# Depthwise-convolution taps spread over the attention loop, with the PSUM banks redivided between scores and the convolution accumulator

A Trainium2 kernel in Tile, reviewed for correctness before it was run.

## The reference

~~~python
import jax, jax.numpy as jnp
from jax import lax
import numpy as np
D_MODEL = 1024
BATCH = 1
SEQ = 512
DEPTH = 1
N_HEADS = 16
HEAD_DIM = 64
N_KV = 4
GROUP = N_HEADS // N_KV
ROPE_DIM = HEAD_DIM // 4
ROPE_THETA = 500000.0
CMP_BLOCK = 32
CMP_STRIDE = 16
CMP_HIDDEN = 4 * HEAD_DIM
SEL_BLOCK = 64
SEL_TOPK = 16
WINDOW = 512
Q_BLOCK = 128
CONV_DIM = D_MODEL
CONV_WIDTH = 31
D_FF = ((8 * D_MODEL // 3 + 255) // 256) * 256
EPS = 1e-6
kernel_name = "hybrid_nsa_conformer_gated_block"
SPLIT_SIZES = [N_HEADS * HEAD_DIM] + [N_KV * HEAD_DIM] * 6 + [3 * N_HEADS, CONV_DIM, CONV_DIM, D_MODEL, D_MODEL]
IN_COLS = sum(SPLIT_SIZES)
def rms_norm(x, g):
    xf = x.astype(jnp.float32)
    y = xf * lax.rsqrt(jnp.mean(xf * xf, axis=-1, keepdims=True) + EPS)
    return (y * g.astype(jnp.float32)).astype(x.dtype)
def rope_tables(positions, dtype):
    inv = ROPE_THETA ** (-jnp.arange(0, ROPE_DIM, 2, dtype=jnp.float32) / ROPE_DIM)
    ang = positions.astype(jnp.float32)[..., None] * inv
    return jnp.cos(ang).astype(dtype), jnp.sin(ang).astype(dtype)
def apply_partial_rope(t, cos, sin):
    half = ROPE_DIM // 2
    c = cos[:, :, None, :]
    s = sin[:, :, None, :]
    t1 = t[..., :half]
    t2 = t[..., half:ROPE_DIM]
    return jnp.concatenate([t1 * c - t2 * s, t2 * c + t1 * s, t[..., ROPE_DIM:]], axis=-1)
def masked_softmax(s, mask):
    s = jnp.where(mask, s, -jnp.inf)
    m = jnp.max(s, axis=-1, keepdims=True)
    m = jnp.where(jnp.isfinite(m), m, 0.0)
    e = jnp.where(mask, jnp.exp(s - m), 0.0)
    d = jnp.sum(e, axis=-1, keepdims=True)
    return e / jnp.where(d > 0, d, 1.0)
def compress_blocks(t, pos_emb, w1, w2):
    B, G, S, Dh = t.shape
    chunks = t.reshape(B, G, S // CMP_STRIDE, CMP_STRIDE, Dh)
    blocks = jnp.concatenate([chunks[:, :, :-1], chunks[:, :, 1:]], axis=3)
    blocks = (blocks + pos_emb).reshape(B, G, -1, CMP_BLOCK * Dh)
    return jax.nn.silu(blocks @ w1) @ w2
def gather_sel_blocks(t, idx):
    B, G, S, Dh = t.shape
    Qn, K = idx.shape[2], idx.shape[3]
    tb = t.reshape(B, G, S // SEL_BLOCK, SEL_BLOCK * Dh)
    g = jax.vmap(jax.vmap(lambda a, i: a[i]))(tb, idx.reshape(B, G, Qn * K))
    return g.reshape(B, G, Qn, K * SEL_BLOCK, Dh)
def nsa_attention(q, k_c, v_c, k_s, v_s, k_w, v_w, gates):
    B, G, R, S, Dh = q.shape
    dt = q.dtype
    scale = HEAD_DIM ** -0.5
    n_cmp = k_c.shape[2]
    n_sel = S // SEL_BLOCK
    top_k = min(SEL_TOPK, n_sel)
    c_end = jnp.arange(n_cmp) * CMP_STRIDE + CMP_BLOCK - 1
    ks = jnp.arange(n_cmp)[:, None] * CMP_STRIDE
    bs = jnp.arange(n_sel)[None, :] * SEL_BLOCK
    overlap = (jnp.clip(jnp.minimum(ks + CMP_BLOCK, bs + SEL_BLOCK) - jnp.maximum(ks, bs), 0)
               .astype(jnp.float32) / CMP_STRIDE)
    k_w_pad = jnp.pad(k_w, ((0, 0), (0, 0), (WINDOW, 0), (0, 0)))
    v_w_pad = jnp.pad(v_w, ((0, 0), (0, 0), (WINDOW, 0), (0, 0)))
    sel_off = jnp.arange(SEL_BLOCK)
    j_all = jnp.arange(n_sel)
    def one_block(i):
        t0 = i * Q_BLOCK
        qb = lax.dynamic_slice_in_dim(q, t0, Q_BLOCK, axis=3)
        gb = lax.dynamic_slice_in_dim(gates, t0, Q_BLOCK, axis=3)
        tpos = t0 + jnp.arange(Q_BLOCK)
        s_c = jnp.einsum('bgrqd,bgnd->bgrqn', qb, k_c).astype(jnp.float32) * scale
        p_c = masked_softmax(s_c, c_end[None, :] <= tpos[:, None])
        o_c = jnp.einsum('bgrqn,bgnd->bgrqd', p_c.astype(dt), v_c)
        imp = jnp.einsum('bgrqn,nj->bgqj', p_c, overlap)
        qblk = tpos // SEL_BLOCK
        forced = (j_all[None, :] == 0) | (j_all[None, :] == qblk[:, None]) | (j_all[None, :] == qblk[:, None] - 1)
        causal = j_all[None, :] <= qblk[:, None]
        score = jnp.where(forced, jnp.inf, jnp.where(causal, imp, -jnp.inf))
        vals, idx = lax.top_k(score, top_k)
        ks_g = gather_sel_blocks(k_s, idx)
        vs_g = gather_sel_blocks(v_s, idx)
        tok = idx[..., None] * SEL_BLOCK + sel_off
        m_s = ((vals != -jnp.inf)[..., None] & (tok <= tpos[:, None, None])).reshape(B, G, Q_BLOCK, top_k * SEL_BLOCK)
        s_s = jnp.einsum('bgrqd,bgqkd->bgrqk', qb, ks_g).astype(jnp.float32) * scale
        p_s = masked_softmax(s_s, m_s[:, :, None])
        o_s = jnp.einsum('bgrqk,bgqkd->bgrqd', p_s.astype(dt), vs_g)
        kw = lax.dynamic_slice_in_dim(k_w_pad, t0, WINDOW + Q_BLOCK, axis=2)
        vw = lax.dynamic_slice_in_dim(v_w_pad, t0, WINDOW + Q_BLOCK, axis=2)
        kpos = t0 - WINDOW + jnp.arange(WINDOW + Q_BLOCK)
        m_w = (kpos[None, :] <= tpos[:, None]) & (kpos[None, :] > tpos[:, None] - WINDOW) & (kpos[None, :] >= 0)
        s_w = jnp.einsum('bgrqd,bgkd->bgrqk', qb, kw).astype(jnp.float32) * scale
        p_w = masked_softmax(s_w, m_w)
        o_w = jnp.einsum('bgrqk,bgkd->bgrqd', p_w.astype(dt), vw)
        return gb[..., 0:1] * o_c + gb[..., 1:2] * o_s + gb[..., 2:3] * o_w
    out = lax.map(one_block, jnp.arange(S // Q_BLOCK))
    return out.transpose(1, 0, 4, 2, 3, 5).reshape(B, S, G * R * Dh)
def conformer_conv(u_a, u_b, conv_w, conv_b, ln_g, ln_b, w_o, b_o):
    z = u_a * jax.nn.sigmoid(u_b)
    zp = jnp.pad(z, ((0, 0), (CONV_WIDTH - 1, 0), (0, 0)))
    z = lax.conv_general_dilated(zp, conv_w, window_strides=(1,), padding='VALID',
                                 dimension_numbers=('NWC', 'WIO', 'NWC'),
                                 feature_group_count=CONV_DIM) + conv_b
    zf = z.astype(jnp.float32)
    mu = jnp.mean(zf, axis=-1, keepdims=True)
    var = jnp.mean(jnp.square(zf - mu), axis=-1, keepdims=True)
    zn = ((zf - mu) * lax.rsqrt(var + EPS) * ln_g.astype(jnp.float32) + ln_b.astype(jnp.float32)).astype(z.dtype)
    return jax.nn.silu(zn) @ w_o + b_o
def setup_inputs(seed: int = 0) -> dict:
    key = jax.random.key(seed)
    ks = jax.random.split(key, 24)
    f32 = jnp.float32
    nrm = lambda k, shape, s: jax.random.normal(k, shape, f32) * s
    d = D_MODEL
    return {
        'x': jax.random.normal(ks[0], (BATCH, SEQ, d), f32),
        'positions': jnp.broadcast_to(jnp.arange(SEQ, dtype=jnp.int32), (BATCH, SEQ)),
        'norm_mix_g': 1.0 + nrm(ks[1], (d,), 0.01),
        'w_in': nrm(ks[2], (d, IN_COLS), d ** -0.5),
        'cmp_k_pos': nrm(ks[3], (CMP_BLOCK, HEAD_DIM), 0.02),
        'cmp_k_w1': nrm(ks[4], (CMP_BLOCK * HEAD_DIM, CMP_HIDDEN), (CMP_BLOCK * HEAD_DIM) ** -0.5),
        'cmp_k_w2': nrm(ks[5], (CMP_HIDDEN, HEAD_DIM), CMP_HIDDEN ** -0.5),
        'cmp_v_pos': nrm(ks[6], (CMP_BLOCK, HEAD_DIM), 0.02),
        'cmp_v_w1': nrm(ks[7], (CMP_BLOCK * HEAD_DIM, CMP_HIDDEN), (CMP_BLOCK * HEAD_DIM) ** -0.5),
        'cmp_v_w2': nrm(ks[8], (CMP_HIDDEN, HEAD_DIM), CMP_HIDDEN ** -0.5),
        'conv_w': nrm(ks[9], (CONV_WIDTH, 1, CONV_DIM), CONV_WIDTH ** -0.5),
        'conv_b': nrm(ks[10], (CONV_DIM,), 0.01),
        'conv_norm_g': 1.0 + nrm(ks[11], (CONV_DIM,), 0.01),
        'conv_norm_b': nrm(ks[12], (CONV_DIM,), 0.01),
        'w_conv_out': nrm(ks[13], (CONV_DIM, d), CONV_DIM ** -0.5),
        'b_conv_out': nrm(ks[14], (d,), 0.01),
        'w_out': nrm(ks[15], (d, d), d ** -0.5),
        'norm_ffn_g': 1.0 + nrm(ks[16], (d,), 0.01),
        'w_ffn_gate': nrm(ks[17], (d, D_FF), d ** -0.5),
        'w_ffn_up': nrm(ks[18], (d, D_FF), d ** -0.5),
        'w_ffn_down': nrm(ks[19], (D_FF, d), D_FF ** -0.5),
        'norm_final_g': 1.0 + nrm(ks[20], (d,), 0.01),
    }
def reference(x, positions, norm_mix_g, w_in, cmp_k_pos, cmp_k_w1, cmp_k_w2, cmp_v_pos, cmp_v_w1, cmp_v_w2,
              conv_w, conv_b, conv_norm_g, conv_norm_b, w_conv_out, b_conv_out, w_out,
              norm_ffn_g, w_ffn_gate, w_ffn_up, w_ffn_down, norm_final_g):
    B, S, _ = x.shape
    cos, sin = rope_tables(positions, x.dtype)
    split_idx = [int(v) for v in np.cumsum(SPLIT_SIZES)[:-1]]
    for _layer in range(DEPTH):
        h = rms_norm(x, norm_mix_g)
        parts = jnp.split(h @ w_in, split_idx, axis=-1)
        (q, kc, vc, ks_, vs_, kw, vw, g_nsa, u_a, u_b, g_attn, g_conv) = parts
        q = apply_partial_rope(q.reshape(B, S, N_HEADS, HEAD_DIM), cos, sin)
        q = q.reshape(B, S, N_KV, GROUP, HEAD_DIM).transpose(0, 2, 3, 1, 4)
        rk = lambda t: apply_partial_rope(t.reshape(B, S, N_KV, HEAD_DIM), cos, sin).transpose(0, 2, 1, 3)
        rv = lambda t: t.reshape(B, S, N_KV, HEAD_DIM).transpose(0, 2, 1, 3)
        k_c = compress_blocks(rk(kc), cmp_k_pos, cmp_k_w1, cmp_k_w2)
        v_c = compress_blocks(rv(vc), cmp_v_pos, cmp_v_w1, cmp_v_w2)
        gates = jax.nn.sigmoid(g_nsa).reshape(B, S, 3, N_KV, GROUP).transpose(0, 3, 4, 1, 2)
        attn = nsa_attention(q, k_c, v_c, rk(ks_), rv(vs_), rk(kw), rv(vw), gates)
        conv = conformer_conv(u_a, u_b, conv_w, conv_b, conv_norm_g, conv_norm_b, w_conv_out, b_conv_out)
        merged = jax.nn.sigmoid(g_attn) * attn + jax.nn.sigmoid(g_conv) * conv
        x = x + merged @ w_out
        h = rms_norm(x, norm_ffn_g)
        x = x + (jax.nn.silu(h @ w_ffn_gate) * (h @ w_ffn_up)) @ w_ffn_down
    return rms_norm(x, norm_final_g)
_first_inputs = setup_inputs
def setup_inputs(seed=0):
    import zlib
    import numpy as np
    out = dict(_first_inputs(seed))
    spreads = {}
    factors = {'norm_mix_g': 8.0,
     'cmp_k_pos': 8.0,
     'cmp_v_pos': 8.0,
     'conv_b': 8.0,
     'conv_norm_g': 8.0,
     'conv_norm_b': 8.0,
     'b_conv_out': 8.0,
     'norm_ffn_g': 8.0,
     'norm_final_g': 5.895}
    for name, (base, spread) in spreads.items():
        noise = np.random.default_rng([zlib.crc32(name.encode()), seed]).standard_normal(out[name].shape)
        drawn = base * np.exp(spread * noise) if base else spread * noise
        out[name] = __import__('jax').numpy.asarray(drawn.astype(out[name].dtype))
    for name, factor in factors.items():
        out[name] = (out[name] * factor).astype(out[name].dtype)
    return out
_narrow_inputs = setup_inputs
def setup_inputs(seed=0):
    out = dict(_narrow_inputs(seed))
    wider = {'cmp_v_pos': 7.01,
     'conv_b': 5.08,
     'conv_norm_g': 7.95,
     'conv_norm_b': 8.09,
     'b_conv_out': 5.78,
     'norm_ffn_g': 4.56,
     'norm_final_g': 6.64}
    for name, times in wider.items():
        mean = out[name].mean()
        out[name] = (mean + times * (out[name] - mean)).astype(out[name].dtype)
    return out
_drawn_inputs = setup_inputs
def setup_inputs(seed=0):
    import zlib
    import numpy as np
    out = dict(_drawn_inputs(seed))
    spreads = {}
    factors = {}
    for name, (base, spread) in spreads.items():
        noise = np.random.default_rng([zlib.crc32(name.encode()), seed]).standard_normal(out[name].shape)
        drawn = base * np.exp(spread * noise) if base else spread * noise
        out[name] = __import__('jax').numpy.asarray(drawn.astype(out[name].dtype))
    for name, factor in factors.items():
        out[name] = (out[name] * factor).astype(out[name].dtype)
    return out
~~~

## The kernel before

This version passed the check below.

Parts that the change does not touch are left out, as marked.

~~~python
import math
from contextlib import ExitStack
import concourse.bass as bass
import concourse.tile as tile
from concourse import mybir
from concourse._compat import with_exitstack
from concourse.masks import make_identity
F32 = mybir.dt.float32
F32R = mybir.dt.float32r
BF = mybir.dt.bfloat16
I32 = mybir.dt.int32
AF = mybir.ActivationFunctionType
OP = mybir.AluOpType
AX = mybir.AxisListType
PSUM = bass.MemoryType.PSUM
D = 1024
S = 512
KT = D // 128
NT = S // 128
DFF = 2816
FT = DFF // 128
TAPS = 31
NCMP = 32
THETA = 500000.0
EPS = 1e-6
NEG = -1e30
TWO_PI = 2.0 * math.pi
C_Q, C_KC, C_VC, C_KS, C_VS, C_KW, C_VW = 0, 1024, 1280, 1536, 1792, 2048, 2304
C_GN, C_UA, C_UB, C_GA, C_GC = 2560, 2608, 3632, 4656, 5680
@with_exitstack
def hybrid_block(
    ctx: ExitStack,
    tc: tile.TileContext,
    x, positions, norm_mix_g, w_in,
    cmp_k_pos, cmp_k_w1, cmp_k_w2, cmp_v_pos, cmp_v_w1, cmp_v_w2,
    conv_w, conv_b, conv_norm_g, conv_norm_b, w_conv_out, b_conv_out,
    w_out, norm_ffn_g, w_ffn_gate, w_ffn_up, w_ffn_down, norm_final_g,
    out,
):
    nc = tc.nc
    x2 = x.rearrange("b s d -> (b s) d")
    o2 = out.rearrange("b s d -> (b s) d")
    cp = ctx.enter_context(tc.tile_pool(name="const", bufs=1))
    wp = ctx.enter_context(tc.tile_pool(name="weights", bufs=6))
    rp = ctx.enter_context(tc.tile_pool(name="res", bufs=2, side="right"))
    apstack = ExitStack()
    ap = apstack.enter_context(tc.tile_pool(name="acts", bufs=16, side="right"))
    psum_a = ExitStack()
    ps = psum_a.enter_context(tc.tile_pool(name="ps", bufs=1, space=PSUM))
    bstack = ExitStack()
    bp = bstack.enter_context(tc.tile_pool(name="mid", bufs=8))
    kp = bstack.enter_context(tc.tile_pool(name="keys", bufs=4))
    astack = ExitStack()
    pa = astack.enter_context(tc.tile_pool(name="att", bufs=1))
    def acts(name, dt=F32):
        return ap.tile([128, S], dt, name=name, tag="A")
    def mid(name, tag="Z"):
        return bp.tile([128, 544 if tag == "Z" else S], F32, name=name, tag=tag)
    phase = {"early": True, "n": 0, "lo_dve": False, "fine": False}
    def dense(name):
        tag = "dense"
        if phase["early"] and phase["lo_dve"]:
            phase["n"] += 1
            tag = ("sc", "dense")[phase["n"] % 2]
        return ps.tile([128, 512], F32, name=name, tag=tag, bufs=2 if tag == "dense" else 3)
    def scp(name):
        return ps.tile([128, 512], F32, name=name, tag="sc", bufs=3)
    def trp(name):
        return ps.tile([128, 512], F32, name=name, tag="tr", bufs=2)
    idn = cp.tile([128, 128], F32, name="idn")
    make_identity(nc, idn)
    idb = cp.tile([128, 128], BF, name="idb")
    nc.vector.tensor_copy(idb, idn)
    ones = cp.tile([128, 128], F32, name="ones")
    nc.vector.memset(ones, 1.0 / D)
    half = cp.tile([128, 4], F32, name="half")
    nc.vector.memset(half, -0.5)
    epsc = cp.tile([128, 1], F32, name="epsc")
    nc.vector.memset(epsc, EPS)
    def rstd_of(ss, n):
        r = cp.tile([128, n], F32, name="rstd", tag="rstd", bufs=4)
        nc.vector.tensor_scalar(r, ss, 1.0 / D, EPS, op0=OP.mult, op1=OP.add)
        nc.gpsimd.tensor_tensor(r, r, half[:, :n], op=OP.pow)
        return r
    warm = cp.tile([128, 1], F32, name="warm")
    nc.scalar.activation(warm, epsc, AF.Square)
    hs = [pa.tile([128, 1056], F32, name=f"x{t}", tag="S4", bufs=4) for t in range(NT)]
    def load_x(t):
        nc.sync.dma_start(hs[t][:, :D], x2[t * 128:(t + 1) * 128, :])
    WG = 2
    def wload_raw(src, k0, nk, c0, ncol):
        pieces = []
        for a in range(0, nk, WG):
            n = min(WG, nk - a)
            raw = wp.tile([128, WG, 256], F32, name="wr", tag="wr", bufs=6)
            r0 = (k0 + a) * 128
            nc.sync.dma_start(raw[:, :n, :ncol],
                              src[r0:r0 + n * 128, c0:c0 + ncol].rearrange("(k p) n -> p k n", p=128))
            pieces.append((raw, n))
        return pieces
    def wload(src, k0, nk, c0, ncol, pieces=None, on_dve=None, tile=None):
        on_dve = phase["lo_dve"] if on_dve is None else on_dve
        eng = nc.vector if on_dve else nc.gpsimd
        tile = tile or (lambda name: wp.tile([128, WG, 256], F32R, name=name, tag=name))
        res = []
        for raw, n in pieces or wload_raw(src, k0, nk, c0, ncol):
            hi, lo = tile("wh"), tile("wl")
            st = n if phase["early"] else min(n, 2)
            for a in range(0, n, st):
                sl = slice(a, min(a + st, n))
# ... lines 111 to 114 left out
    def wload_wide(src, k, c0, ncol=512):
        wide = [wp.tile([128, WG, 256], dt, name=n, tag=n, bufs=6 if n == "wr" else None)
# ... lines 117 to 119 left out
        nc.scalar.copy(hi, raw)
        (nc.vector if phase["lo_dve"] else nc.gpsimd).tensor_sub(lo, raw, hi.bitcast(F32))
        return hi, lo
    load_x(0)
# ... lines 124 to 127 left out
    vst = pa.tile([48, 128], F32, name="vst", tag="pt", bufs=5)
    vecs = [norm_mix_g, conv_b, conv_norm_g, conv_norm_b, b_conv_out, norm_ffn_g]
    for i, v in enumerate(vecs):
        nc.scalar.dma_start(vst[8 * i:8 * i + 8, :], v.rearrange("(a p) -> a p", p=128))
    pv0 = trp("tvec")
    nc.tensor.transpose(pv0[:, :48], vst, idn[:48, :48])
    vec = cp.tile([128, 6, 8], F32, name="vec")
# ... lines 135 to 139 left out
    def norm_x(ts):
        rs = []
        for t in ts:
            ss = cp.tile([128, 1], F32, name="ss", tag="ss", bufs=4)
            sq = pa.tile([128, D], BF, name="xsq", tag="pt", bufs=5)
# ... lines 145 to 151 left out
    for th in range(2):
        if th == 0:
            scaled = norm_x((0, 1))
        else:
            with tc.issue_after(evac.ins):
                norm_x((2, 3))
        hsl = slice(256 * th, 256 * th + 256)
        for k in range(KT):
# ... lines 160 to 165 left out
            nc.vector.scalar_tensor_tensor(hT_lo[k][:, hsl], p[:, :256], g_mix[:, k:k + 1],
                                           hT_hi[k][:, hsl].bitcast(F32), op0=OP.mult, op1=OP.subtract)
            if th == 0 and k in (1, 4):
                with tc.issue_after(scaled):
                    ws0.append(wload(None, 0, 4, 0, 256, pieces=raw0[len(ws0)], on_dve=True))
    pst = cp.tile([4, 128], I32, name="pst")
    nc.sync.dma_start(pst, positions.rearrange("b (a p) -> (b a) p", p=128))
    cst = pa.tile([124, 2, 128], F32, name="cst", tag="pt", bufs=5)
# ... lines 174 to 179 left out
    def chan_g(src, c0, act_hi, act_lo, evac, ncol=256, halves=((0, S),), ws=None):
# ... lines 181 to 190 left out
        if fine:
            ws.append(wload(src, 0, 4, c0, ncol))
            yield 0
        p = [dense("pch") for _ in range(nm_)]
        for n0, n1 in halves:
            for kh in range(2):
                if not fine and not given and n0 == 0:
                    ws.append(wload(src, 4 * kh, 4, c0, ncol))
                for m in range(nm_):
                    if fine and m == 0 and kh == 0:
                        ws.append(wload(src, 4, 4, c0, ncol))
                    for kk in range(4):
                        part(p[m], m, kh, kk, n0, n1)
                        if fine and kk < 3:
                            yield 640
                    if kh and n1 == S:
                        evac(m, p[m])
                    if fine:
                        yield 640
                if not fine:
                    yield 0
    def tok_g(src, c0, act_hi, act_lo, evac, tts=(0, 1, 2, 3)):
        nu = len(tts) // 2
        ws = []
        def part(p, u, kh, j, kk):
# ... lines 216 to 219 left out
            mm3(p[:, 256 * j:256 * j + 256], act_hi[k][:, sl], act_lo[k][:, sl], wh, wl,
                k == 0 and j == 0, k == KT - 1)
        fine = phase["fine"]
        if fine:
            ws.append(wload(src, 0, 4, c0, 256))
            yield 0
        p = [dense("ptk") for _ in range(nu)]
        for kh in range(2):
            if not fine:
# ... lines 229 to 231 left out
            for u in range(nu):
                for j in range(2):
                    for kk in range(4):
                        part(p[u], u, kh, j, kk)
                        if fine and kk % 2 and (kk, j) != (3, 1):
                            yield 640
                if kh:
                    evac(tts[2 * u], p[u].rearrange("p (j c) -> p j c", j=2))
                if fine:
                    yield 640
            if not fine:
                yield 0
    def chan(*a, **k):
        for _ in chan_g(*a, **k):
# ... lines 246 to 252 left out
    cw = cp.tile([128, TAPS, 8], F32, name="cw")
    nc.vector.tensor_scalar(cw.rearrange("p a b -> p (a b)"), pc0[:, :248], 0.5, None, op0=OP.mult)
    psf = cp.tile([4, 128], F32, name="psf")
# ... lines 256 to 258 left out
    post = cp.tile([128, NT], F32, name="post")
    nc.vector.tensor_copy(post, pp0[:, :4])
    inv = cp.tile([128, 8], F32, name="inv")
    for i in range(8):
        nc.vector.memset(inv[:, i:i + 1], float(THETA ** (-(2.0 * i) / 16.0)))
    ang = cp.tile([128, NT, 8], F32, name="ang")
    nc.vector.tensor_tensor(ang, post[:, :, None].to_broadcast([128, NT, 8]),
                            inv[:, None, :].to_broadcast([128, NT, 8]), op=OP.mult)
    MAGIC = 12582912.0
    kq = cp.tile([128, NT, 8], F32, name="kq")
# ... lines 269 to 272 left out
    for bits in (7, 15, 24, None):
        if bits is None:
            part = rest
        else:
            q = 2.0 ** (bits - 3)
            part = math.floor(rest * q) / q if bits < 24 else math.floor(rest * 2.0 ** 23) / 2.0 ** 23
        rest -= part
        nc.vector.scalar_tensor_tensor(ang, kq, -part, ang, op0=OP.mult, op1=OP.add)
    nc.vector.tensor_scalar(ang, ang, 3.1415925, -3.1415925, op0=OP.min, op1=OP.max)
    mdiag = cp.tile([128, 288], BF, name="mdiag")
# ... lines 283 to 288 left out
    for i in range(NT):
        m = mdiag[:, 128:160] if i == 0 else cp.tile([128, NCMP], BF, name=f"mcmp{i}")
# ... lines 291 to 295 left out
    valid = cp.tile([128, 1], F32, name="valid")
    nc.gpsimd.memset(valid, 1.0)
    nc.gpsimd.affine_select(out=valid, in_=valid, pattern=[[0, 1]], compare_op=OP.is_ge, fill=0.0,
                            base=-31, channel_multiplier=1)
    zs = [mid("z") for _ in range(8)]
    z_done = [None]
    def ub_g(c, **kw):
        def ev(m, p):
            z = zs[2 * c + m]
            nc.vector.memset(z[:, 0:TAPS - 1], 0.0)
            z_done[0] = nc.scalar.activation(z[:, TAPS - 1:TAPS - 1 + S], p, AF.Tanh, scale=0.5).ins
        return chan_g(w_in, C_UB + 256 * c, hT_hi, hT_lo, ev, **kw)
    def ua_g(c):
        def ev(m, p):
            z = zs[2 * c + m][:, TAPS - 1:TAPS - 1 + S]
            nc.vector.scalar_tensor_tensor(z, z, 1.0, p, op0=OP.add, op1=OP.mult)
        return chan_g(w_in, C_UA + 256 * c, hT_hi, hT_lo, ev)
    def run_all(*gens):
        gens = list(gens)
        while gens:
            for g_ in list(gens):
                if next(g_, gens) is gens:
                    gens.remove(g_)
    run_all(ub_g(0, halves=((0, 256), (256, S)), ws=ws0))
    sn = cp.tile([128, NT, 8], F32, name="sn")
    cs = cp.tile([128, NT, 8], F32, name="cs")
# ... lines 322 to 326 left out
    cos2 = cp.tile([128, NT, 2, 8], F32, name="cos2")
    nc.vector.tensor_copy(cos2, cs[:, :, None, :].to_broadcast([128, NT, 2, 8]))
    nsn = cp.tile([128, NT, 8], F32, name="nsn")
    nc.vector.tensor_scalar(nsn, sn, -1.0, None, op0=OP.mult)
    rope = (cos2.rearrange("p t a b -> p t (a b)"), nsn, sn)
    run_all(ua_g(0))
    for c in range(1, 3):
        run_all(ub_g(c))
        run_all(ua_g(c))
    gate = cp.tile([128, NT, 48], F32, name="gate")
    def rope_rows(p, u, nh, dst):
# ... lines 338 to 340 left out
        A = pa.tile([128, 2, nh, 16], F32, name="ropeA", tag="ropeA", bufs=1)
        B = pa.tile([128, 2, nh, 16], F32, name="ropeB", tag="ropeB", bufs=1)
# ... lines 343 to 346 left out
    ktile = [kp.tile([128, 1056], F32R, name=f"kst{g}", tag="K") for g in range(4)]
    def key_blk(j, b):
        o = 544 + 128 * j if b else 128 * (3 - j)
        return slice(o, o + 128)
    def roped_tokens(c0, evT):
        tiles = []
        def ev(u, p):
            kd = pa.tile([128, 2, 4, 64], F32, name="kd", tag="pt", bufs=5)
# ... lines 355 to 358 left out
            tiles.append(kd)
        yield from tok_g(w_in, c0, hT_hi, hT_lo, ev)
        for gp in range(2):
            q = trp("tk")
# ... lines 363 to 366 left out
    def cmp_raw(c0, roped):
        raw = [pa.tile([128, S], F32, name="kcraw", tag="q", bufs=8) for _ in range(2)]
# ... lines 369 to 373 left out
        if roped:
            run_all(roped_tokens(c0, evT))
            return raw
        tiles = []
        def ev(u, p):
            kd = pa.tile([128, 2, 4, 64], F32, name="kd", tag="pt", bufs=5)
# ... lines 380 to 389 left out
    def cmp_prep(raw, pos, w2):
        pstg = pa.tile([16, 128], F32, name="pstg", tag="pstg", bufs=1)
# ... lines 392 to 394 left out
        pt = pa.tile([128, 16], F32, name="cpos", tag="cpos", bufs=1)
        nc.vector.tensor_copy(pt, pp[:, :16])
        w2t = pa.tile([128, 2, 64], F32, name="w2t", tag="w2t", bufs=1)
        nc.scalar.dma_start(w2t, w2.rearrange("(k p) n -> p k n", p=128))
        parts = []
        for ab in range(2):
            tmp = rp.tile([128, 1024], F32, name="kctmp", tag="qd")
            hi = pa.tile([128, 1056], F32R, name="kchi", tag="S4", bufs=4)
            lo = pa.tile([128, 1056], F32R, name="kclo", tag="S4", bufs=4)
# ... lines 404 to 414 left out
    def cmp_mlp(prep, w1, res):
        parts, w2t = prep
        hp = ps.tile([128, 512], F32, name="phid", tag="pv", bufs=1)
        for ab in range(2):
            hi, lo = parts[ab]
            for q4 in range(2):
                ws = wload(w1, 8 * ab + 4 * q4, 4, 0, 256)
                for kk in range(4):
                    j = 4 * q4 + kk
                    o = j + 8 * ab
                    mm3(hp[:, :256], hi[:, o:o + 1017:8], lo[:, o:o + 1017:8], *ws[kk],
                        ab == 0 and j == 0, ab == 1 and j == 7)
                yield
        hid = pa.tile([128, 256], F32, name="hid", tag="pt", bufs=5)
        nc.scalar.activation(hid, hp[:, :256], AF.Silu)
# ... lines 430 to 435 left out
    def fin_k(hid, w2t):
        tp = hid_T(hid)
        hT = pa.tile([128, 2, 128], F32, name="hTk", tag="pt", bufs=5)
# ... lines 439 to 446 left out
    vcmp = pa.tile([128, 4, 128], F32R, name="vcmp")
    nc.gpsimd.memset(vcmp.bitcast(F32), 0.0)
    def fin_v(hid, w2t):
        tp = hid_T(hid)
        hT = pa.tile([128, 2, 4, 2, 32], F32, name="hTv", tag="pt", bufs=5)
# ... lines 452 to 462 left out
    def keys(c0, b):
        def evT(gp, q):
            for gg in range(2):
                r = slice(64 * gg, 64 * gg + 64)
                r2 = slice(64 - 64 * gg, 128 - 64 * gg)
                K = ktile[2 * gp + gg]
                if b:
                    nc.scalar.copy(K[r, 544:1056], q[r, :])
                    nc.vector.tensor_sub(K[r2, 544:1056], q[r, :], K[r, 544:1056].bitcast(F32))
                else:
                    for j in range(NT):
                        js = slice(128 * j, 128 * j + 128)
# ... lines 475 to 478 left out
    def values(c0, b):
        vt = pa.tile([128, NT, 4, 2, 64], F32R, name=f"v{b}")
# ... lines 481 to 489 left out
    def values_gates(ev):
        n = 304
        p = [dense("pvg"), dense("pvg"), ps.tile([128, 512], F32, name="pvg", tag="pv", bufs=1), trp("pvg")]
# ... lines 493 to 496 left out
        for k in range(4):
            ws.append(wload_wide(w_in, k, C_VW, n))
            for t in range(NT):
                part(t, k)
        yield
        for k in range(4, KT):
            ws.append(wload_wide(w_in, k, C_VW, n))
# ... lines 504 to 509 left out
        nc.vector.tensor_scalar(gate[:, 0, 0:16], gate[:, 0, 0:16], valid, None, op0=OP.mult)
        yield
    def query_dense(g, qd):
        def ev(u, p):
            d = rp.tile([128, 2, 4, 2, 64], F32, name="qd", tag="qd")
# ... lines 515 to 525 left out
            A = pa.tile([128, 2, 4, 16], F32, name="ropeA", tag="ropeA", bufs=1)
            B = pa.tile([128, 2, 4, 16], F32, name="ropeB", tag="ropeB", bufs=1)
# ... lines 528 to 534 left out
    def query_split(qd, pr):
        res = []
        for h in (2 * pr, 2 * pr + 1):
# ... lines 538 to 541 left out
            hi = pa.tile([128, S], F32R, name="qhi", tag="q", bufs=8)
            lo = pa.tile([128, S], F32R, name="qlo", tag="q", bufs=8)
# ... lines 544 to 549 left out
    vals = []
    run_all(keys(C_KS, 0))
    prep_k = cmp_prep(raw_k, cmp_k_pos, cmp_k_w2)
    run_all(keys(C_KW, 1))
    hid_k, hid_v = [], []
    mk = cmp_mlp(prep_k, cmp_k_w1, hid_k)
    run_all(mk, values(C_VS, 0))
    prep_v = cmp_prep(raw_v, cmp_v_pos, cmp_v_w2)
    run_all(values(C_VW, 1))
    fin_k(*hid_k)
    qds = {0: []}
    mv = cmp_mlp(prep_v, cmp_v_w1, hid_v)
    run_all(mv, query_dense(0, qds[0]))
    pcs = []
    for j in range(2):
        t_ = pa.tile([128, 256], F32R, name=f"pc{j}")
# ... lines 566 to 568 left out
    def unit(g, qs, i, m, pr):
        tsl = slice(128 * i, 128 * i + 128)
        Dn = cp.tile([128, 3, 2], F32, name="Dn", tag="Dn", bufs=3)
# ... lines 572 to 577 left out
        elif i < 3:
            banks = [(s0, 544, [(sblk.start, sblk.stop, dg), (512, 544, mcmp[i])], [(1, s0, 512), (0, 512, 544)]),
                     (544, w1, [(wblk.start, wblk.stop, dg)], [(2, 544, w1)])]
        else:
            banks = [(0, 512, [(0, 128, dg)], [(1, 0, 512)]),
                     (544, 1056, [(wblk.start, wblk.stop, dg)], [(2, 544, 1056)]),
                     (512, 544, [(512, 544, mcmp[i])], [(0, 512, 544)])]
        for hh in range(2):
            qh, ql = qs[hh]
            K = ktile[g]
            nm = cp.tile([128, 3], F32, name="nm", tag="nm", bufs=4)
            P = pa.tile([128, 1056], F32, name="P", tag="S4", bufs=4)
            for (a, e, masks, branches) in banks:
                sc = scp("sc")
                nc.tensor.matmul(sc[:, :e - a], qh[:, tsl], K[:, a:e], start=True, stop=False)
                nc.tensor.matmul(sc[:, :e - a], ql[:, tsl], K[:, a:e], start=False, stop=False)
                for mi, (ma_, me, mt) in enumerate(masks):
                    nc.tensor.matmul(sc[:, ma_ - a:me - a], idb, mt, start=False, stop=(mi == len(masks) - 1))
                for (b, ba, be) in branches:
                    nc.vector.tensor_reduce(out=nm[:, b:b + 1], in_=sc[:, ba - a:be - a], axis=AX.X, op=OP.max,
                                            negate=True)
                for (b, ba, be) in branches:
                    nc.scalar.activation(P[:, ba:be], sc[:, ba - a:be - a], AF.Exp, bias=nm[:, b:b + 1],
                                         accum_out=Dn[:, b, hh:hh + 1])
                if (a, e) == banks[-1][:2]:
                    Ps.append(P)
                if (hh, a, e) != (1,) + banks[-1][:2]:
                    yield
        R = cp.tile([128, 3, 2], F32, name="R", tag="R", bufs=3)
        nc.vector.reciprocal(R.rearrange("p a b -> p (a b)"), Dn.rearrange("p a b -> p (a b)"))
# ... lines 608 to 610 left out
        for hh in range(2):
            P = Ps[hh]
            for (b, ba, be) in ((1, s0, 512), (2, 544, w1), (0, 512, 544)):
                nc.vector.tensor_scalar(P[:, ba:be], P[:, ba:be], R[:, b, hh:hh + 1], None, op0=OP.mult)
        yield "scored"
        pv = ps.tile([128, 256], F32, name="pv", tag="pv", bufs=1)
        def spread(j):
# ... lines 618 to 621 left out
            ph = pa.tile([128, S], F32R, name="pth", tag="pt", bufs=5)
            pl = pa.tile([128, S], F32R, name="ptl", tag="pt", bufs=5)
# ... lines 624 to 627 left out
            t4 = trp("tPc")
            for hh in range(2):
                nc.tensor.transpose(t4[:32, 128 * hh:128 * hh + 128], Ps[hh][:, 512:544], idn)
            pc = pcs[cnt[0] % 2]
            cnt[0] += 1
            nc.scalar.copy(pc[0:32, :], t4[:32, :256])
            nc.vector.tensor_sub(pc[32:64, :], t4[:32, :256], pc[0:32, :].bitcast(F32))
            return pc
        pp = spread(0)
        yield
        for j in range(i + 1):
            ph, pl = pp
            pp = spread(j + 1) if j < i else spread_c()
            for b in range(2):
                lh = vals[b][:, j, g].rearrange("p a d -> p (a d)")
                nc.tensor.matmul(pv, lh, ph[:, 256 * b:256 * b + 256], start=(j == 0 and b == 0), stop=False)
                nc.tensor.matmul(pv, lh, pl[:, 256 * b:256 * b + 256], start=False, stop=False)
            yield
        pc = pp
        nc.tensor.matmul(pv, vcmp[:, g, :], pc, start=False, stop=True)
        att = pa.tile([128, 128], F32, name="att", tag="att", bufs=2)
        tmp = pa.tile([64, 256], F32, name="pvt", tag="pvt", bufs=1)
        nc.scalar.copy(tmp, pv[64:128, :])
        for hh in range(2):
            nc.vector.tensor_add(att[64 * hh:64 * hh + 64, :], pv[0:64, 128 * hh:128 * hh + 128],
                                 tmp[:, 128 * hh:128 * hh + 128])
        if 8 * g + 4 * pr + i >= 16:
            nc.vector.scalar_tensor_tensor(m[:, tsl], m[:, tsl], 1.0, att, op0=OP.add, op1=OP.mult)
        else:
            nc.gpsimd.tensor_mul(m[:, tsl], m[:, tsl], att)
            nc.gpsimd.tensor_add(m[:, tsl], m[:, tsl], att)
    def tanh_tiles(c0, dst):
        def ev(m, p):
            nc.scalar.activation(dst[m], p, AF.Tanh, scale=0.5)
        return chan_g(w_in, c0, hT_hi, hT_lo, ev)
    cts = [None] * 8
    def conv_pair(c0, step=TAPS):
        for c in (c0, c0 + 1):
            cts[c] = mid(f"ct{c}", "C")
        acc = [scp("cacc") for _ in range(2)] if c0 < 6 else cts[6:8]
        for j in range(TAPS):
            if j and j % step == 0:
                yield
            for c in (c0, c0 + 1):
                z, a = zs[c], acc[c - c0]
                if j == 0:
                    nc.scalar.activation(a, z[:, 0:S], AF.Identity, scale=cw[:, 0, c:c + 1], bias=cb[:, c:c + 1])
                else:
                    nc.vector.scalar_tensor_tensor(cts[c] if j == TAPS - 1 else a, z[:, j:j + S], cw[:, j, c:c + 1],
                                                   a, op0=OP.mult, op1=OP.add)
    norm = {}
    stages = [14, 16, 17, 20, 21]
    def conv_norm(stage):
        cc = [c[:, :S] for c in cts]
        if stage == 0:
            acc = pa.tile([128, S], F32, name="acc", tag="acc", bufs=1)
            nc.gpsimd.tensor_add(acc, cc[0], cc[1])
            for c in range(2, 8):
                nc.gpsimd.tensor_add(acc, acc, cc[c])
            norm["sum"] = acc
        elif stage == 1:
            p = trp("pstat")
            nc.tensor.matmul(p, ones, norm["sum"], start=True, stop=True)
            mean = pa.tile([128, S], F32, name="mean", tag="acc", bufs=1)
            nc.scalar.copy(mean, p)
            for c in range(8):
                nc.vector.tensor_sub(cc[c], cc[c], mean)
        elif stage == 2:
            acc = pa.tile([128, S], F32, name="acc2", tag="acc", bufs=1)
            nc.scalar.activation(acc, cc[0], AF.Square)
            for c in range(1, 8):
                sq = pa.tile([128, S], F32, name="sq", tag="pt", bufs=5)
                nc.scalar.activation(sq, cc[c], AF.Square)
                nc.gpsimd.tensor_add(acc, acc, sq)
            norm["sum"] = acc
        elif stage == 3:
            p = trp("pvar")
            nc.tensor.matmul(p, ones, norm["sum"], start=True, stop=True)
            rs = pa.tile([128, S], F32, name="rs", tag="acc", bufs=1)
            nc.scalar.activation(rs, p, AF.Sqrt, bias=epsc)
            nc.vector.reciprocal(rs, rs)
            norm["rs"] = rs
        elif stage == 4:
            for c in range(8):
                nc.vector.tensor_mul(cc[c], cc[c], norm["rs"])
            for c in range(8):
                nc.scalar.activation(cc[c], cc[c], AF.Silu, scale=lng[:, c:c + 1], bias=lnb[:, c:c + 1])
# ... lines 715 to 723 left out
    def gc_key():
        kt_ = kp.tile([128, 1056], F32, name="gc", tag="K")
# ... lines 726 to 730 left out
    def y_split():
        for c in range(8):
            cc = cts[c][:, :S]
            hi, lo = acts(f"yh{c}", F32R), acts(f"yl{c}", F32R)
            nc.scalar.copy(hi, cc)
# ... lines 736 to 738 left out
    def conv_out_g(c):
        def ev(m, p):
            ch = 2 * c + m
            cv = cts[ch][:, :S]
            nc.vector.scalar_tensor_tensor(cv, p, bco[:, ch:ch + 1], gcs[ch], op0=OP.add, op1=OP.mult)
        return chan_g(w_conv_out, 256 * c, y_hi, y_lo, ev)
    m_hi, m_lo = [None] * 8, [None] * 8
    def merge(ch, halves=(0, 1)):
        if m_hi[ch] is None:
            m_hi[ch], m_lo[ch] = acts(f"mhi{ch}", F32R), acts(f"mlo{ch}", F32R)
        sl = slice(256 * halves[0], 256 * halves[-1] + 256)
        cv = cts[ch][:, sl]
        nc.vector.tensor_add(cv, cv, ma[ch][:, sl])
        nc.scalar.copy(m_hi[ch][:, sl], cv)
        nc.vector.tensor_sub(m_lo[ch][:, sl], cv, m_hi[ch][:, sl].bitcast(F32))
    x1 = [None] * NT
    def load_x1(t, pool, tag):
        x1[t] = pool.tile([128, D], F32, name=f"x1_{t}", tag=tag, bufs=2)
        nc.sync.dma_start(x1[t], x2[t * 128:(t + 1) * 128, :])
    def w_out_g(th, c):
        fine = phase["fine"]
        ws = [wload_wide(w_out, k, 512 * c) for k in range(4)]
        yield 0
        p = [dense("ptk") for _ in range(2)]
        for kh in range(2):
            if kh == 0:
                ws += [wload_wide(w_out, k, 512 * c) for k in range(4, KT)]
            for j in range(2):
                t = 2 * th + j
                sl = slice(128 * t, 128 * t + 128)
                for kk in range(4):
                    k = 4 * kh + kk
                    mm3(p[j], m_hi[k][:, sl], m_lo[k][:, sl], *ws[k], k == 0, k == KT - 1)
                    if fine and (kk, kh) != (3, 1):
                        yield 640
                if kh:
                    xs = x1[t][:, 512 * c:512 * c + 512]
                    nc.vector.scalar_tensor_tensor(xs, p[j], 0.5, xs, op0=OP.mult, op1=OP.add)
                    if fine:
                        yield 640
    gts = {}
    run_all(conv_pair(0))
    run_all(ga_g(0))
    qs = {(0, 0): query_split(qds[0], 0)}
    fin_v(*hid_v)
    qs[0, 1] = query_split(qds[0], 1)
    run_all(conv_pair(2), conv_pair(4))
    last_conv = None
    work = []
    debt = [0.0]
    def fill(ns):
        debt[0] += ns
        while work and debt[0] > 0:
            c = next(work[0], None)
            if c is None:
                work.pop(0)
            elif c:
                debt[0] -= c
    def fill_until(gen):
        while gen in work:
            c = next(work[0], None)
            if c is None:
                work.pop(0)
            elif c:
                debt[0] -= c
    def mixed(a, na, b, nb):
        steps = [((2 * k + 1) * nb, a) for k in range(na)] + [((2 * k + 1) * na, b) for k in range(nb)]
        return [g_ for _, g_ in sorted(steps, key=lambda s: s[0])]
    phase["fine"] = True
    pend = iter(())
    need = []
    for n in range(32):
        g, pr, i = n // 8, n // 4 % 2, n % 4
        if n % 8 == 0:
            for g_ in need:
                fill_until(g_)
            if g < 3:
                qds[g + 1] = []
                need = [query_dense(g + 1, qds[g + 1]), ga_g(g + 1)]
                work += ([ub_g(3), ua_g(3)] if g == 0 else []) + need
            if g == 0:
                gx = bp.tile([128, 1024], F32, name="gx", tag="gx", bufs=1)
                work.append(gc_g([gx[:, 0:512], gx[:, 512:1024]]))
            else:
                work.append(gc_key())
            if g:
                qs[g, 0] = query_split(qds[g], 0)
        if i == 0:
            ma.append(gts[g][pr])
        cur = unit(g, qs[g, pr], i, ma[-1], pr)
        na, nc_ = (2, 4, 4, 6)[i], ((n - 1) % 4 + 3 if n else 0)
        f = 520 if n < 24 else 800
        for gen in mixed(cur, na, pend, nc_):
            next(gen, None)
            fill(f)
        pend = cur
        if n == 24:
            fill_until(work[-1] if work else None)
            y_split()
            work += [conv_out_g(c) for c in range(4)]
        if n == 25:
            qs[3, 1] = query_split(qds[3], 1)
            for t in range(2):
                load_x1(t, rp, "qd")
        elif g and n % 8 == 1:
            qs[g, 1] = query_split(qds[g], 1)
        if n == 29:
            while work:
                fill_until(work[-1])
            for ch in range(7):
                merge(ch)
        if n == 30:
            merge(7, (0,))
            phase["lo_dve"] = True
            work += [w_out_g(0, c) for c in range(2)]
        if n >= 6:
            if n == 6:
                last_conv = conv_pair(6, 4)
            next(last_conv, None)
        if n in stages:
            conv_norm(stages.index(n))
    for _ in pend:
        fill(800)
    while work:
        fill_until(work[-1])
    phase["fine"] = False
    merge(7, (1,))
    astack.close()
    bstack.close()
    phase["lo_dve"] = True
    phase["early"] = True
    hp = ctx.enter_context(tc.tile_pool(name="hid", bufs=16))
    for t in range(2, NT):
        load_x1(t, hp, "x1")
    h2_hi = [hp.tile([128, S], F32R, name=f"h2hi{k}", tag="H") for k in range(KT)]
    h2_lo = [hp.tile([128, S], F32R, name=f"h2lo{k}", tag="H") for k in range(KT)]
    def h2_norm(th, hh):
        for t, h in zip((2 * th, 2 * th + 1), hh):
            ss = cp.tile([128, 1], F32, name="ss", tag="ss", bufs=4)
            nc.scalar.activation(h, x1[t], AF.Square, accum_out=ss)
            r = rstd_of(ss, 1)
            nc.vector.tensor_scalar(h, x1[t], r, None, op0=OP.mult)
    def h2_T(th, hh):
        for k in range(KT):
            p = trp("th2")
            for j in range(2):
                nc.tensor.transpose(p[:, 128 * j:128 * j + 128], hh[j][:, 128 * k:128 * k + 128], idn)
            sl = slice(256 * th, 256 * th + 256)
            nc.scalar.activation(h2_hi[k][:, sl], p[:, :256], AF.Copy, scale=g_ffn[:, k:k + 1])
            nc.vector.scalar_tensor_tensor(h2_lo[k][:, sl], p[:, :256], g_ffn[:, k:k + 1],
                                           h2_hi[k][:, sl].bitcast(F32), op0=OP.mult, op1=OP.subtract)
    hh = [hp.tile([128, D], F32, name="h2", tag="h2", bufs=2) for j in range(2)]
    h2_norm(0, hh)
    run_all(w_out_g(1, 0))
    h2_T(0, hh)
    run_all(w_out_g(1, 1))
    apstack.close()
    fp = ctx.enter_context(tc.tile_pool(name="ffn", bufs=1))
    a_hi = [fp.tile([128, S], F32R, name=f"ahi{f}") for f in range(FT)]
    a_lo = [fp.tile([128, S], F32R, name=f"alo{f}") for f in range(FT)]
    hh = [hp.tile([128, D], F32, name="h2", tag="h2", bufs=2) for j in range(2)]
    h2_norm(1, hh)
    gfin = fp.tile([128, D], F32, name="gfin")
    nc.gpsimd.dma_start(gfin, norm_final_g[None, :].to_broadcast([128, D]))
    def ffn_chunk(c, n0, n1):
        sgs = []
        def ev_g(m, p):
            s_ = fp.tile([128, S], F32, name="sil", tag="sil", bufs=3)
# ... lines 907 to 914 left out
        for src, ev in ((w_ffn_gate, ev_g), (w_ffn_up, ev_u)):
            p = [dense("pf") for _ in range(2)]
            for kh in range(2):
                ws = wload(src, 4 * kh, 4, 256 * c, 256)
# ... lines 919 to 931 left out
    sums = fp.tile([128, NT, 3], F32, name="sums")
    def out_piece(t, j, c0, c1, o):
        xs = x1[t][:, c0:c1]
        nc.vector.tensor_add(xs, o, xs)
        sq = fp.tile([128, 512], BF, name="sqf", tag="sqf", bufs=2)
        nc.scalar.activation(sq[:, :c1 - c0], xs, AF.Square, accum_out=sums[:, t, j:j + 1])
    pd = [dense("pd") for _ in range(NT)]
    for k in range(FT):
        wh, wl = wload_wide(w_ffn_down, k, 0)
# ... lines 941 to 943 left out
    for t in range(NT):
        out_piece(t, 0, 0, 512, pd[t])
    pd = [dense("pd") for _ in range(2)]
    for k0 in range(0, FT, 4):
        nk = min(4, FT - k0)
        ws = wload(w_ffn_down, k0, nk, 512, 256)
        for t in range(NT):
            o = pd[t // 2][:, 256 * (t % 2):256 * (t % 2) + 256]
            sl = slice(128 * t, 128 * t + 128)
            for kk in range(nk):
                k = k0 + kk
                mm3(o, a_hi[k][:, sl], a_lo[k][:, sl], *ws[kk],
                    k == 0 and t % 2 == 0, k == FT - 1)
    for t in range(NT):
        out_piece(t, 1, 512, 768, pd[t // 2][:, 256 * (t % 2):256 * (t % 2) + 256])
    nw = 6 * WG
    wk = wload(w_ffn_down, 0, nw, 768, 256)
    for k0 in range(nw, FT, WG):
        wk += wload(w_ffn_down, k0, min(WG, FT - k0), 768, 256, tile=lambda name: hp.tile(
            [128, S], F32R, name=name, tag="H").rearrange("p (k n) -> p k n", k=2))
    s01 = fp.tile([128, NT], F32, name="s01")
# ... lines 965 to 968 left out
    for t in range(NT):
        o = dense("pd")[:, :256]
        sl = slice(128 * t, 128 * t + 128)
        for k in range(FT):
            mm3(o, a_hi[k][:, sl], a_lo[k][:, sl], wk[k][0], wk[k][1], k == 0, k == FT - 1)
        out_piece(t, 2, 768, 1024, o)
        r = cp.tile([128, 1], F32, name="rstd", tag="rstd", bufs=4)
# ... lines 976 to 985 left out
_INS = ['x', 'positions', 'norm_mix_g', 'w_in', 'cmp_k_pos', 'cmp_k_w1', 'cmp_k_w2', 'cmp_v_pos', 'cmp_v_w1',
        'cmp_v_w2', 'conv_w', 'conv_b', 'conv_norm_g', 'conv_norm_b', 'w_conv_out', 'b_conv_out', 'w_out',
        'norm_ffn_g', 'w_ffn_gate', 'w_ffn_up', 'w_ffn_down', 'norm_final_g']
_OUTS = [((1, 512, 1024), 'float32')]
def kernel(**inputs):
    import numpy as _np
    import concourse.bacc as _bacc
    from concourse.bass_utils import run_bass_kernel_spmd as _run
    nc = _bacc.Bacc("TRN2", target_bir_lowering=False, num_devices=1)
    arrays, args = {}, []
    for name in _INS:
        a = _np.ascontiguousarray(_np.asarray(inputs[name]))
        arrays[f"in_{name}_dram"] = a
        args.append(nc.dram_tensor(f"in_{name}_dram", a.shape, mybir.dt.from_np(a.dtype), kind="ExternalInput").ap())
    for i, (shape, dtype) in enumerate(_OUTS):
        dt = mybir.dt.from_np(_np.dtype(dtype))
        args.append(nc.dram_tensor(f"out_{i}_dram", shape, dt, kind="ExternalOutput").ap())
# ... lines 1003 to 1007 left out
~~~

## The change

The depthwise convolution is recast as a generator that issues one tap at a time. Channel groups 4 to 7 can then run in the gaps of the attention units rather than as a block before the loop and in bursts from unit 6 on. One PSUM bank moves from the score tag to a dedicated accumulator tag `cv`, so a long-lived accumulation does not hold a score slot. Groups 0 to 3 still finish before the loop, and the other four are chained and advanced once per step of the interleaved score and value work.

~~~diff
--- before.py
+++ after.py
@@ -1,4 +1,5 @@
+import itertools
 import math
 from contextlib import ExitStack
 import concourse.bass as bass
 import concourse.tile as tile
@@ -61,11 +62,11 @@
         tag = "dense"
         if phase["early"] and phase["lo_dve"]:
             phase["n"] += 1
             tag = ("sc", "dense")[phase["n"] % 2]
-        return ps.tile([128, 512], F32, name=name, tag=tag, bufs=2 if tag == "dense" else 3)
+        return ps.tile([128, 512], F32, name=name, tag=tag, bufs=2)
     def scp(name):
-        return ps.tile([128, 512], F32, name=name, tag="sc", bufs=3)
+        return ps.tile([128, 512], F32, name=name, tag="sc", bufs=2)
     def trp(name):
         return ps.tile([128, 512], F32, name=name, tag="tr", bufs=2)
     idn = cp.tile([128, 128], F32, name="idn")
     make_identity(nc, idn)
@@ -660,22 +661,22 @@
         def ev(m, p):
             nc.scalar.activation(dst[m], p, AF.Tanh, scale=0.5)
         return chan_g(w_in, c0, hT_hi, hT_lo, ev)
     cts = [None] * 8
-    def conv_pair(c0, step=TAPS):
-        for c in (c0, c0 + 1):
+    def conv_taps(chans):
+        acc = {}
+        for k, c in enumerate(chans):
             cts[c] = mid(f"ct{c}", "C")
-        acc = [scp("cacc") for _ in range(2)] if c0 < 6 else cts[6:8]
+            acc[c] = ps.tile([128, 512], F32, name="cacc", tag="cv", bufs=1) if k == 0 else scp("cacc")
         for j in range(TAPS):
-            if j and j % step == 0:
-                yield
-            for c in (c0, c0 + 1):
-                z, a = zs[c], acc[c - c0]
+            for c in chans:
+                z, a = zs[c], acc[c]
                 if j == 0:
                     nc.scalar.activation(a, z[:, 0:S], AF.Identity, scale=cw[:, 0, c:c + 1], bias=cb[:, c:c + 1])
                 else:
                     nc.vector.scalar_tensor_tensor(cts[c] if j == TAPS - 1 else a, z[:, j:j + S], cw[:, j, c:c + 1],
                                                    a, op0=OP.mult, op1=OP.add)
+                yield 0
     norm = {}
     stages = [14, 16, 17, 20, 21]
     def conv_norm(stage):
         cc = [c[:, :S] for c in cts]
@@ -776,15 +777,15 @@
                     nc.vector.scalar_tensor_tensor(xs, p[j], 0.5, xs, op0=OP.mult, op1=OP.add)
                     if fine:
                         yield 640
     gts = {}
-    run_all(conv_pair(0))
+    run_all(conv_taps((0, 1)))
     run_all(ga_g(0))
     qs = {(0, 0): query_split(qds[0], 0)}
     fin_v(*hid_v)
     qs[0, 1] = query_split(qds[0], 1)
-    run_all(conv_pair(2), conv_pair(4))
-    last_conv = None
+    run_all(conv_taps((2, 3)))
+    taps = itertools.chain(*(conv_taps((c,)) for c in range(4, 8)))
     work = []
     debt = [0.0]
     def fill(ns):
         debt[0] += ns
@@ -829,8 +830,9 @@
         na, nc_ = (2, 4, 4, 6)[i], ((n - 1) % 4 + 3 if n else 0)
         f = 520 if n < 24 else 800
         for gen in mixed(cur, na, pend, nc_):
             next(gen, None)
+            next(taps, None)
             fill(f)
         pend = cur
         if n == 24:
             fill_until(work[-1] if work else None)
@@ -850,12 +852,8 @@
         if n == 30:
             merge(7, (0,))
             phase["lo_dve"] = True
             work += [w_out_g(0, c) for c in range(2)]
-        if n >= 6:
-            if n == 6:
-                last_conv = conv_pair(6, 4)
-            next(last_conv, None)
         if n in stages:
             conv_norm(stages.index(n))
     for _ in pend:
         fill(800)
~~~

## The check

The check is the build for the chip, then a run in the instruction-level simulator with its race detector on. The run must end, and the outputs must be finite and agree with the reference within bounds. The ways it can end:

A. it passes
B. a data race: two accesses to the same memory (SBUF, PSUM or DRAM) that nothing orders, a PSUM bank conflict among them
C. a semaphore race: a wait that different increments can meet, or an increment or clear that is not ordered with a wait and can change what the wait sees
D. deadlock or hang: instructions wait on each other for ever, whether the build finds the cycle, the simulator stops, or the run times out
E. NaN or inf turns up in an output or on the way
F. wrong values: finite, but they differ from the reference by more than the check allows
G. a read of memory that was never written or still holds another tile's data, or an access out of bounds
H. the build refuses the kernel: no space, an operand or instruction that the hardware rules do not allow, or a check of the builder such as low-precision accumulation
I. the chip stops the program with an error

## The review, before the run

**PSUM budget.** The visible tags were dense 2 + sc 3 + tr 2 + pv 1 = 8 banks. They are now dense 2 + sc 2 + tr 2 + pv 1 + cv 1 = 8. The PSUM page of the Trainium skill gives 8 banks of 2 KiB per partition, and each `[128, 512]` F32 tile fills one, so the pool fits.

**Two `sc` slots.** `unit` consumes each `sc` with its reductions and Exp before it needs a third, so two slots only reduce overlap. In the tail, `dense` alternates "sc" and "dense". The four live `pd` tiles take two of each, which just fits. Some lines that may use `scp` are not shown.

**`cv` with one slot.** Channel c+1's tap 0 on ScalarE waits for channel c's tap 30 on VectorE, which was issued earlier. There is no cycle. `conv_taps((0, 1))` and `conv_taps((2, 3))` each take one `cv` and one `sc` and finish before the loop.

**Operands.** Each tap after tap 0 reads `z` from SBUF and one PSUM tensor, and tap 30 writes `cts[c]` in SBUF. This is the same form as before for channels 0 to 5.

**Inputs of channels 6 and 7.** `zs[6]` and `zs[7]` come from `ub_g(3), ua_g(3)`, queued at n = 0 ahead of `need`. By n = 8, `fill` has drained both. Channel 6 starts at call 63, and the calls through n = 7 total 62, so its first tap is issued at n = 8 after `z` is written. Safe.

**Completion of the taps against `conv_norm`.** This is the place that deserves the least trust. The chain holds 4 × 31 = 124 taps, one per `next(taps, None)`. Each trip of n makes na + nc_ calls, with `(2, 4, 4, 6)[i]` and `(n - 1) % 4 + 3`, and nc_ is 0 at n = 0.

- n = 0..3: 2, 7, 8, 11, total 28.
- n = 4..7: 8, 7, 8, 11, total 62.
- n = 8..11: 8, 7, 8, 11, total 96.
- n = 12, 13, 14: 8, 7, 8, total 119.
- n = 15: 11, total 130.

`stages = [14, 16, 17, 20, 21]` is unchanged, so `conv_norm(0)` is traced at the end of trip 14, after 119 calls. Channel 7 begins at call 94 and has received 26 taps, j = 0..25. Its last five taps come in trip 15.

Only `j == TAPS - 1` writes `cts[7]`; every earlier tap writes the PSUM accumulator. At n = 14, `nc.gpsimd.tensor_add(acc, acc, cc[c])` with c = 7 therefore reads a tile that exists by name and has no writer yet.

Tile derives dependencies from the order in which the code issues accesses. It cannot make this read wait for a write that comes later, and it would order the later write after the read instead. Tag "C" has eight slots for eight tiles, so this slot has no earlier user and its bytes were never written.

The old version avoided this. `conv_pair(6, 4)` started at n = 6, needed eight `next` calls and ended at n = 13, one trip before stage 0.

**Consequence.** The read of unwritten `cts[7]` comes first. If it were let through, the simulator's NaN fill would enter `norm["sum"]`. The ones matmul would then carry it into `mean`, and from there into every channel. Stages 1 to 4 come after trip 15 and would see a complete `cts[7]`, but the sum is already bad.

**Races.** Tile orders every visible pair of accesses, including the late write of `cts[7]` after its early read. No manual semaphores are touched.

**Numerics.** Tap order and the fp32 accumulation per channel are unchanged.

Chances: A 4%, B 1%, C 1%, D 6%, E 18%, F 4%, G 60%, H 5%, I 1%.

Forecast: G.

## The result

The version read memory that it had not written, or went out of bounds.

~~~text
RuntimeError: Attempt to read data for sbuf tensor ct7_4007 (id: 601) accessed memory that's uninitialized
~~~

## The repair

A later version passed the same check. Against the failing version:

~~~diff
--- before.py
+++ after.py
@@ -671,19 +671,19 @@
             for c in chans:
                 z, a = zs[c], acc[c]
                 if j == 0:
                     nc.scalar.activation(a, z[:, 0:S], AF.Identity, scale=cw[:, 0, c:c + 1], bias=cb[:, c:c + 1])
                 else:
                     nc.vector.scalar_tensor_tensor(cts[c] if j == TAPS - 1 else a, z[:, j:j + S], cw[:, j, c:c + 1],
                                                    a, op0=OP.mult, op1=OP.add)
                 yield 0
     norm = {}
-    stages = [14, 16, 17, 20, 21]
+    stages = [16, 17, 18, 20, 21]
     def conv_norm(stage):
         cc = [c[:, :S] for c in cts]
         if stage == 0:
             acc = pa.tile([128, S], F32, name="acc", tag="acc", bufs=1)
             nc.gpsimd.tensor_add(acc, cc[0], cc[1])
             for c in range(2, 8):
                 nc.gpsimd.tensor_add(acc, acc, cc[c])
             norm["sum"] = acc
         elif stage == 1:
@@ -848,18 +848,20 @@
             while work:
                 fill_until(work[-1])
             for ch in range(7):
                 merge(ch)
         if n == 30:
             merge(7, (0,))
             phase["lo_dve"] = True
             work += [w_out_g(0, c) for c in range(2)]
         if n in stages:
+            for _ in taps:
+                pass
             conv_norm(stages.index(n))
     for _ in pend:
         fill(800)
     while work:
         fill_until(work[-1])
     phase["fine"] = False
     merge(7, (1,))
     astack.close()
     bstack.close()
~~~

## Which parts matter

Each of these was run through the same check:

- only the part of the repair at lines 680 to 680 (from `stages = [14, 16, 17, 20, 21]`) of the failing version: passed the check
- only the part of the repair at lines 857 to 857 (from `conv_norm(stages.index(n))`) of the failing version: passed the check

## Why

The failing version moves channels 4 to 7 of the convolution into one chain, `taps = itertools.chain(*(conv_taps((c,)) for c in range(4, 8)))`. The chain advances one tap per step of the attention loop, at `next(taps, None)`. The schedule of its consumer, `stages = [14, 16, 17, 20, 21]`, was left as it was.

**Length of the chain.** `conv_taps` yields once per tap when given one channel, and `TAPS = 31`. Four channels therefore need 4 × 31 = 124 calls. Channel 7's tap 0 is call 94, and its tap 30 is call 124.

**Calls per trip.** Each trip n makes na + nc_ calls, with na from `(2, 4, 4, 6)[i]` and nc_ from `((n - 1) % 4 + 3 if n else 0)`.

- Trips 0 to 3 make 2 + 7 + 8 + 11 = 28.
- Trips 4 to 7 make 8 + 7 + 8 + 11 = 34, a running total of 62.
- Trips 8 to 11 make another 34, a running total of 96.
- Trips 12, 13 and 14 make 8 + 7 + 8 = 23, a running total of 119.
- Trip 15 makes 11, a running total of 130.

**The event.** `if n in stages:` stands after the step loop, so `conv_norm(0)` is issued at the end of trip 14, after 119 calls. Channel 7 has then had taps 0 to 25. Taps 0 to 29 write only the PSUM accumulator. The choice `cts[c] if j == TAPS - 1 else a` writes `cts[7]` at tap 30 alone, which is call 124, the fifth call of trip 15.

The tile object exists since call 94, through `cts[c] = mid(f"ct{c}", "C")`, so the list comprehension in `conv_norm` does not fail. The last pass of `nc.gpsimd.tensor_add(acc, acc, cc[c])`, with c = 7, reads it with no earlier write in code order. Dependencies follow the order of issue, so nothing could hold that read back for a write issued later.

The message names `ct7_4007`. Channels 0 to 6 were complete: channel 6's last tap is call 93, in trip 11. The message does not name the reading instruction. Stage 1, the next to touch `cts[7]`, is issued in trip 16 after the write, so the stage 0 add is the only visible read ahead of it.

**The repair.** It has two parts, and each passed the check alone.

- `stages = [16, 17, 18, 20, 21]` issues stage 0 at the end of trip 16. The chain ran out in trip 15, so tap 30 of channel 7 comes first in code order.
- `for _ in taps:` with `pass`, placed before `conv_norm(stages.index(n))`, issues the remaining taps first. With the old stages it issues calls 120 to 124 at the end of trip 14. This ties the producer to the consumer whatever the counts are.

Both are cures: the full sum of tap 30 now reaches `cts[7]` before it is read. Neither fills the tile with a placeholder. With both in place the drain finds an empty chain at trip 16, so it acts only as a guard.

In the new list, only the first entry matters for this fault; by the count, 15 would also do (not run). With 16 as the first entry, the second and third had to move as well: `stages.index(n)` returns the first match and each trip runs at most one stage, so a second entry left at 16 would never run stage 1, and a third left at 17 beside a second of 17 would never run stage 2. The evidence does not show which choice is faster.

## On a chip

By the code, yes: the add would take whatever bytes lie in the slot of `cts[7]` into the channel sum, and the mean subtracted from all eight channels would be wrong. Nothing shown describes a chip check that would stop such a read; this was not run on a chip.

## The review in hindsight

The forecast was right, and the call count decided it: 119 calls by the end of trip 14 against 124 needed, set beside the unchanged `stages` list. The second deciding step was to see that only `j == TAPS - 1` writes `cts[7]`, so that a channel that is nearly done has written nothing the reader can use. The review named the same tensor and the same add that explain the tool's message.

It placed the NaN route second, with 18 percent on E. The run stopped at the read itself, as the review had said would come first. The other doubts it closed, two `sc` slots and the single `cv` slot, are supported by the passing repairs, which keep both. No real flaw shows.

## What to carry to other kernels

When a producer is turned into a generator advanced a step at a time, count its steps against the loop trip at which the consumer is issued, and recount whenever the steps or the trips change. Check which step writes the tile the consumer reads, because an accumulation held elsewhere until its last step leaves that tile unwritten. Exhausting the generator just before the consumer makes the order of these two independent of the counts; here that alone passed. Check then that the inputs of the drained steps are already written at that point.
